# Key and value halves of the first projection strip trade PSUM banks, with the release bookkeeping and consumers moved to match

A Trainium2 kernel in raw Bass, reviewed for correctness before it was run.

## The reference

~~~python
import jax, jax.numpy as jnp
from jax import lax
import numpy as np
D_MODEL = 1024
BATCH = 1
SEQ = 512
DEPTH = 1
D_CONV = D_MODEL
CONV_WIDTH = 3
HEAD_DIM = 64
N_HEADS = D_MODEL // HEAD_DIM
N_KV_HEADS = N_HEADS // 8
GROUP = N_HEADS // N_KV_HEADS
WINDOW = 128
BLOCK = 128
N_BUCKETS = 32
MAX_DISTANCE = 128
D_FF = 4 * D_MODEL
EPS = 1e-6
NEG_INF = -1e30
Q_COLS = N_HEADS * HEAD_DIM
KV_COLS = N_KV_HEADS * HEAD_DIM
IN_COLS = 3 * D_CONV + Q_COLS + 2 * KV_COLS + 2 * D_MODEL
SPLITS = (D_CONV, 2 * D_CONV, 3 * D_CONV,
          3 * D_CONV + Q_COLS,
          3 * D_CONV + Q_COLS + KV_COLS,
          3 * D_CONV + Q_COLS + 2 * KV_COLS,
          3 * D_CONV + Q_COLS + 2 * KV_COLS + D_MODEL)
kernel_name = "hybrid_conv_swa_gated_block"
def rmsnorm(x, g):
    xf = x.astype(jnp.float32)
    y = xf * lax.rsqrt(jnp.mean(xf * xf, axis=-1, keepdims=True) + EPS)
    return (y * g.astype(jnp.float32)).astype(x.dtype)
def t5_causal_bucket(dist):
    n = np.maximum(dist, 0)
    max_exact = N_BUCKETS // 2
    ratio = np.log(np.maximum(n, max_exact).astype(np.float32) / max_exact) / np.log(MAX_DISTANCE / max_exact)
    large = max_exact + (ratio * (N_BUCKETS - max_exact)).astype(np.int32)
    large = np.minimum(large, N_BUCKETS - 1)
    return np.where(n < max_exact, n, large).astype(np.int32)
def short_conv(u, w):
    c = u.shape[-1]
    return lax.conv_general_dilated(
        u, w[:, None, :].astype(u.dtype), window_strides=(1,),
        padding=[(CONV_WIDTH - 1, 0)],
        dimension_numbers=("NWC", "WIO", "NWC"),
        feature_group_count=c)
def sliding_window_attention(q, k, v, sinks, rel_bias):
    b, t = q.shape[0], q.shape[1]
    nb = t // BLOCK
    qb = q.reshape(b, nb, BLOCK, N_KV_HEADS, GROUP, HEAD_DIM)
    pad = ((0, 0), (BLOCK, 0), (0, 0), (0, 0))
    kp = jnp.pad(k, pad).reshape(b, nb + 1, BLOCK, N_KV_HEADS, HEAD_DIM)
    vp = jnp.pad(v, pad).reshape(b, nb + 1, BLOCK, N_KV_HEADS, HEAD_DIM)
    kb = jnp.concatenate([kp[:, :-1], kp[:, 1:]], axis=2)
    vb = jnp.concatenate([vp[:, :-1], vp[:, 1:]], axis=2)
    s = jnp.einsum("bnqkgd,bnskd->bnkgqs", qb, kb).astype(jnp.float32) * (HEAD_DIM ** -0.5)
    qi = np.arange(BLOCK)[:, None]
    kj = np.arange(2 * BLOCK)[None, :]
    dist = qi + BLOCK - kj
    in_window = (dist >= 0) & (dist < WINDOW)
    bias = rel_bias.astype(jnp.float32)[t5_causal_bucket(dist)]
    bias = jnp.transpose(bias, (2, 0, 1)).reshape(N_KV_HEADS, GROUP, BLOCK, 2 * BLOCK)
    key_pos = np.arange(nb)[:, None] * BLOCK + kj - BLOCK
    mask = in_window[None] & (key_pos >= 0)[:, None, :]
    s = jnp.where(mask[:, None, None], s + bias, NEG_INF)
    sink = jnp.broadcast_to(sinks.astype(jnp.float32).reshape(N_KV_HEADS, GROUP, 1, 1),
                            s.shape[:-1] + (1,))
    p = jax.nn.softmax(jnp.concatenate([s, sink], axis=-1), axis=-1)[..., :-1]
    o = jnp.einsum("bnkgqs,bnskd->bnqkgd", p.astype(vb.dtype), vb)
    return o.reshape(b, t, N_HEADS * HEAD_DIM)
def setup_inputs(seed: int = 0) -> dict:
    key = jax.random.key(seed)
    ks = jax.random.split(key, 14)
    f32 = jnp.float32
    nrm = lambda k, shape, scale: jax.random.normal(k, shape, f32) * scale
    return {
        "x": nrm(ks[0], (BATCH, SEQ, D_MODEL), 1.0),
        "attn_norm_g": 1.0 + nrm(ks[1], (DEPTH, D_MODEL), 0.05),
        "w_in": nrm(ks[2], (DEPTH, D_MODEL, IN_COLS), D_MODEL ** -0.5),
        "conv_w": nrm(ks[3], (DEPTH, CONV_WIDTH, D_CONV), CONV_WIDTH ** -0.5),
        "w_conv_out": nrm(ks[4], (DEPTH, D_CONV, D_MODEL), D_CONV ** -0.5),
        "attn_sinks": nrm(ks[5], (DEPTH, N_HEADS), 0.5),
        "rel_bias": nrm(ks[6], (N_BUCKETS, N_HEADS), 0.5),
        "w_attn_out": nrm(ks[7], (DEPTH, Q_COLS, D_MODEL), Q_COLS ** -0.5),
        "w_o": nrm(ks[8], (DEPTH, D_MODEL, D_MODEL), D_MODEL ** -0.5),
        "mlp_norm_g": 1.0 + nrm(ks[9], (DEPTH, D_MODEL), 0.05),
        "w_up": nrm(ks[10], (DEPTH, D_MODEL, D_FF), D_MODEL ** -0.5),
        "w_down": nrm(ks[11], (DEPTH, D_FF, D_MODEL), D_FF ** -0.5),
        "final_norm_g": 1.0 + nrm(ks[12], (D_MODEL,), 0.05),
    }
def reference(x, attn_norm_g, w_in, conv_w, w_conv_out, attn_sinks, rel_bias, w_attn_out, w_o,
              mlp_norm_g, w_up, w_down, final_norm_g):
    b, t, _ = x.shape
    for l in range(DEPTH):
        h = rmsnorm(x, attn_norm_g[l])
        proj = h @ w_in[l]
        u_b, u_c, u_x, q, k, v, g_conv, g_attn = jnp.split(proj, SPLITS, axis=-1)
        y_conv = (u_b * short_conv(u_c * u_x, conv_w[l])) @ w_conv_out[l]
        attn = sliding_window_attention(
            q.reshape(b, t, N_HEADS, HEAD_DIM),
            k.reshape(b, t, N_KV_HEADS, HEAD_DIM),
            v.reshape(b, t, N_KV_HEADS, HEAD_DIM),
            attn_sinks[l], rel_bias)
        y_attn = attn @ w_attn_out[l]
        mixed = jax.nn.sigmoid(g_conv) * y_conv + jax.nn.sigmoid(g_attn) * y_attn
        x = x + mixed @ w_o[l]
        h2 = rmsnorm(x, mlp_norm_g[l])
        x = x + jnp.square(jax.nn.relu(h2 @ w_up[l])) @ w_down[l]
    return rmsnorm(x, final_norm_g)
_drawn_inputs = setup_inputs
def setup_inputs(seed=0):
    import zlib
    import numpy as np
    out = dict(_drawn_inputs(seed))
    spreads = {}
    factors = {'attn_sinks': 8.0}
    for name, (base, spread) in spreads.items():
        noise = np.random.default_rng([zlib.crc32(name.encode()), seed]).standard_normal(out[name].shape)
        drawn = base * np.exp(spread * noise) if base else spread * noise
        out[name] = __import__('jax').numpy.asarray(drawn.astype(out[name].dtype))
    for name, factor in factors.items():
        out[name] = (out[name] * factor).astype(out[name].dtype)
    return out
~~~

## The kernel before

This version passed the check below.

Parts that the change does not touch are left out, as marked.

~~~python
from contextlib import ExitStack
import numpy as np
import concourse.bass as bass
from concourse import mybir
F32 = mybir.dt.float32
F32R = mybir.dt.float32r
ALU = mybir.AluOpType
ACT = mybir.ActivationFunctionType
P = 128
D = 1024
T = 512
KT = D // P
TB = T // P
HEADS, KV, HD = 16, 2, 64
QUADS = 4
WINDOW, BUCKETS, MAX_DIST = 128, 32, 128
FF = 4 * D
EPS, NEG = 1e-6, -1e30
SCALE = HD ** -0.5
COL_B, COL_C, COL_X, COL_Q = 0, D, 2 * D, 3 * D
COL_KV = 4 * D
COL_GC = COL_KV + 2 * KV * HD
COL_GA = COL_GC + D
SC = 256
S_KV, S_Q = 0, 1
S_MIX = S_Q + 4
S_OUT = S_MIX + 3 * 4
S_WO = S_OUT + 4 * 4
S_MLP = S_WO + 4
STRIPS = S_MLP + 8 * 4
# ... lines 31 to 34 left out
    large = np.minimum(exact + (ratio * (BUCKETS - exact)).astype(np.int32), BUCKETS - 1)
    return np.where(n < exact, n, large)
def weight_slot(s):
    if s < S_MIX:
        return 0 if s == S_KV else (1, 2)[(s - S_Q) % 2]
    if s < S_OUT:
        return (1, 0, 2)[(s - S_MIX) % 3]
    return (1, 0, 2, 0)[(s - S_OUT) % 4]
def raw_slot(c):
    if c < 2 * S_Q:
        return 2 + c
    if c < 2 * S_MIX:
        return (c - 2 * S_Q) % 4
    if c < 2 * S_OUT:
        return (c - 2 * S_MIX) % 3
    return (0, 1, 3, 2)[(c - 2 * S_OUT) % 4]
def raw_uses(c):
    return sum(raw_slot(x) == raw_slot(c) for x in range(c + 1))
def raw_back(c):
    return next((d for d in range(1, c + 1) if raw_slot(c - d) == raw_slot(c)), None)
KINDS = (["kv"] + ["q"] * 4 + ["c", "x", "b"] * 4 + ["gc", "co", "ga", "ao"] * 4 + ["up"] * 16)
FREES = {"kv": "DA", "q": "DA", "c": "AA", "x": "DD", "b": "DD", "gc": "AA", "co": "DD", "ga": "AA",
         "ao": "DD", "up": "AA"}
def row_matrix(s):
    if S_WO <= s < S_MLP:
        return 0
    return (s - S_MLP) // 8 + 1 if s >= S_MLP and (s - S_MLP) % 8 >= 4 else None
def transposed_before(s):
    return sum(row_matrix(x) is None for x in range(s))
def frees(engine, half, t):
    return sum(FREES[KINDS[x]][half] == engine for x in range(t + 1))
class Pass:
    def __init__(self, reg, first, end):
        self.reg, self.first, self.end = reg, first, end
def at(f, x, step, it):
    if isinstance(it, int):
        return f(x + step * it)
    v = [f(x + step * i) for i in range(it.first, it.end)]
    slope = v[1] - v[0]
    assert all(b - a == slope for a, b in zip(v, v[1:]))
    return it.reg * slope + (v[0] - slope * it.first)
def keys_of(n):
    return ((1,), P) if isinstance(n, int) and n == 0 else ((0, 1), 0)
def index(it):
    return it if isinstance(it, int) else it.reg
def first_of(it):
    return it if isinstance(it, int) else it.first
def build(nc, x, attn_norm_g, w_in, conv_w, w_conv_out, attn_sinks, rel_bias, w_attn_out, w_o,
          mlp_norm_g, w_up, w_down, final_norm_g, out):
    ctx = ExitStack()
    with ctx:
        base = -(-nc.sbuf_base // 64) * 64
        top = [base]
        def place(name, shape, dt=F32, offset=None):
            size = 4 * int(np.prod(shape[1:]))
            if offset is None:
                offset = top[0]
                top[0] = -(-(offset + size) // 64) * 64
# ... lines 93 to 142 left out
        bias_rows = nc.dram_tensor("bias_rows", (HEADS, 3 * P), F32)
        bank = [ctx.enter_context(nc.psum_tensor(f"bank{i}", [P, T], F32)) for i in range(8)]
        B_SC, B_PT, B_PV, B_VT = 2, 4, 6, 7
        def sem(name):
            return ctx.enter_context(nc.semaphore(name))
# ... lines 148 to 184 left out
        def f32(ap):
            return ap.bitcast(F32)
        def cols(start, size):
            return bass.ds(start, size)
        block = ctx.enter_context(nc.Block())
        @block.sync
        def _(sp):
            def load_chunk(c, step, it, src):
                its = [it] if isinstance(it, int) else range(it.first, it.end)
                backs = [raw_back(c + step * i) for i in its]
# ... lines 195 to 198 left out
                dst = raw[n][:, :].rearrange("p (k n) -> p k n", k=src.shape[1])
                sp.dma_start(dst, src).then_inc(raw_in[n], 16)
            def load_t(s, step, it, w, col):
                v = w.rearrange("(k p) n -> p k n", p=P)
# ... lines 203 to 250 left out
            pool.wait_ge(ident_step, 2)
            g.affine_select(out=ident[:, :], in_=ident[:, :], compare_op=ALU.not_equal, fill=1.0, base=0,
                            pattern=[[-1, P]], channel_multiplier=1).then_inc(ident_step, 1)
            with nc.allow_non_contiguous_dma("a table of 32 x 16"):
                pool.dma_start(rbt[:, :], rel_bias.rearrange("b h -> h b")).then_inc(table_in, 16)
            pool.dma_start(sink[:, :], bass.AP(attn_sinks.tensor, 0, [[0, P], [1, HEADS]])).then_inc(table_in, 16)
            g.memset(ext[:, :], NEG).then_inc(ext_step, 1)
            pool.wait_ge(table_in, 16 * 2)
            pool.wait_ge(ext_step, 1)
            bucket = t5_bucket(np.arange(WINDOW))
            for b in range(BUCKETS):
                dist = np.flatnonzero(bucket == b)
                m0, n = 2 * P - 1 - int(dist[-1]), len(dist)
                g.tensor_copy(ext[:, m0:m0 + n], rbt[:, b:b + 1].to_broadcast([HEADS, n])).then_inc(ext_step, 1)
            for t in (pr[:, :, :, 0:P], f32(vs[:, 0, :, :, :]), tz[:, :, 0:2]):
                g.memset(t, 0.0).then_inc(zeroed, 1)
        N_ZEROED = 3
        @block.tensor
        def _(pe):
            mm = nc.tensor.matmul
            def transposed_strip(s, step, it, t, tstep, rhs, hooks={}, k_wait=None,
                                 bank_wait=None, by_chunk=False):
                first = first_of(it)
                w = wgt[weight_slot(s + step * first)][:, :, :].rearrange("p c (k n) -> p c k n", k=KT)
                quarters = [(j, e) for j in range(2) for e in range(2)]
                if by_chunk:
                    quarters = [(j, e) for e, j in quarters]
                for q, (j, e) in enumerate(quarters):
                    if e == 0 and t + tstep * first > 0:
                        who = FREES[KINDS[t - 1 + tstep * first]][j]
                        wait(pe, (free_act if who == "A" else free_dve)[j],
                             at(lambda v: frees(who, j, v), t - 1, tstep, it))
                    if e == 0 and bank_wait:
                        bank_wait(j)
                    if j == 0:
                        wait(pe, lo_ready, at(lambda v: 2 * v + e + 1, s, step, it))
                    for k in range(4 * e, 4 * e + 4):
                        if j == 0 and k_wait:
                            k_wait(k)
                        wh = w[:, 0, k, j * P:(j + 1) * P]
                        wl = w[:, 1, k, j * P:(j + 1) * P]
                        mm(bank[j][:, :], wh, rhs[:, 0, k, :], start=(k == 0), stop=False)
                        mm(bank[j][:, :], wh, rhs[:, 1, k, :], start=False, stop=False)
                        last = mm(bank[j][:, :], wl, rhs[:, 0, k, :], start=False, stop=(k == KT - 1))
                    if e == 1:
                        last.then_inc(half_ready[j], 1)
                    for f in hooks.get(q, ()):
                        f()
            def row_strip(s, step, it, m, ch, kh, lhs, k_wait=None, hooks={}):
                w = wgt[weight_slot(s + step * first_of(it))][:, :, :].rearrange("p c (k n) -> p c k n", k=4)
                for b in range(TB):
                    acc = bank[4 + b if ch == 0 else b]
                    if kh == 0 and (not isinstance(m, int) or m > 0):
                        wait(pe, row_free, 8 * (m - 1) + (4 * ch + b + 1))
                    for kk in range(4):
                        k = 4 * kh + kk
                        if b == 0 and kk % 2 == 0:
                            wait(pe, lo_ready, at(lambda v: 2 * v + kk // 2 + 1, s, step, it))
                        if b == 0 and k_wait:
                            k_wait(k)
                        lh = lhs[:, 0, k, b * P:(b + 1) * P]
                        ll = lhs[:, 1, k, b * P:(b + 1) * P]
                        mm(acc[:, :], lh, w[:, 0, kk, :], start=(k == 0), stop=False)
                        mm(acc[:, :], ll, w[:, 0, kk, :], start=False, stop=False)
                        last = mm(acc[:, :], lh, w[:, 1, kk, :], start=False, stop=(k == KT - 1))
                        if k == KT - 1:
                            last.then_inc(row_ready, 1)
                        elif kk == 3 and b == TB - 1:
                            last.then_inc(row_part, 1)
                    for f in hooks.get(b, ()):
                        f()
            def scores(n, qd):
                if qd == 0:
                    pe.wait_ge(free_dve[0], 1)
                    wait(pe, qs_ready, 2 * n + 2)
                wait(pe, logits, 4 * n + qd)
                kbs, lo = keys_of(n)
                keys = cols((n + kbs[0] - 1) * P, len(kbs) * P)
                for i in range(4):
                    head = 4 * qd + i
                    acc = bank[B_SC + i // 2][:, 256 * (i % 2) + lo:256 * (i % 2) + 256]
                    q = qs[:, head // 2, head % 2, :]
                    kg = head // (HEADS // KV)
                    mm(acc, q, khi[:, kg, keys], start=True, stop=False)
                    last = mm(acc, q, klo[:, kg, keys], start=False, stop=True)
                last.then_inc(qk_ready, 1)
            def transpose_probs(n, qd):
                wait(pe, p_ready, 4 * n + (qd + 1))
                wait(pe, pt_ready, 8 * n + 2 * qd)
                kbs, _ = keys_of(n)
                for kb in kbs:
                    for i in range(4):
                        c = 2 * (i % 2) + i // 2
                        last = nc.tensor.transpose(bank[B_PT + kb][:, c * P:(c + 1) * P],
                                                   pr[:, qd % 2, i, kb * P:(kb + 1) * P], ident[:, :])
                    last.then_inc(t_ready, 2 // len(kbs))
            def values(n, qd):
# ... lines 348 to 350 left out
                wait(pe, pv_out, 4 * n + qd)
                kg = qd // 2
                steps = [(kb, part) for kb in keys_of(n)[0] for part in range(2)]
                for e, (kb, part) in enumerate(steps):
                    last = mm(bank[B_PV][:, :], vs[:, kb, kg, :, :].rearrange("p a d -> p (a d)"), pt[:, part, kb, :],
                              start=(e == 0), stop=(e == len(steps) - 1))
                last.then_inc(pv_ready, 1)
            def x_transpose(b, k):
                return nc.tensor.transpose(bank[k][:, b * P:(b + 1) * P], xn[:, b, k * P:(k + 1) * P], ident[:, :])
            pe.wait_ge(ident_step, 3)
            for b in range(TB):
                pe.wait_ge(xn_ready, b + 1)
                for k in range(KT - 1):
                    x_transpose(b, k)
                if b == 0:
                    pe.wait_ge(rows_in, 16 * 3)
                    nc.tensor.transpose(bank[KT - 1][:, 0:5 * KT], prow[:, :],
                                        ident[0:5 * KT, 0:5 * KT]).then_inc(par_t, 1)
                    continue
                if b == 1:
                    pe.wait_ge(par_ready, 1)
                    x_transpose(0, KT - 1).then_inc(xt_ready, 1)
                x_transpose(b, KT - 1).then_inc(xt_ready, 1)
            def first_tile(k):
                pe.wait_ge(h_ready, k + 1)
            transposed_strip(S_KV, 0, 0, 0, 0, h, k_wait=first_tile, by_chunk=True)
            def value_transposes():
                pe.wait_ge(free_act[1], 1)
                for b in range(TB):
                    last = nc.tensor.transpose(bank[B_VT][:, b * P:(b + 1) * P], ty[:, 1, b * P:(b + 1) * P],
                                               ident[:, :])
                last.then_inc(vt_done, 1)
            with pe.Fori(0, 2) as i:
                it = Pass(i, 0, 2)
                transposed_strip(S_Q, 2, it, 1, 2, h)
                transposed_strip(S_Q + 1, 2, it, 2, 2, h)
            value_transposes()
            def mixer_block(n, it, before):
                def on(f, m, qd):
                    return lambda: f(m, qd)
                prev = before is not None
                transposed_strip(S_MIX, 3, it, 5, 3, h, hooks={
                    1: [on(values, before, 2)] if prev else [],
                    2: [on(scores, n, 0)] + ([on(transpose_probs, before, 3)] if prev else [])})
                transposed_strip(S_MIX + 1, 3, it, 6, 3, h, hooks={
                    0: ([on(values, before, 3)] if prev else []) + [on(scores, n, 1)],
                    2: [on(transpose_probs, n, 0)],
                    3: [on(scores, n, 2)]})
                transposed_strip(S_MIX + 2, 3, it, 7, 3, h, hooks={
# ... lines 400 to 402 left out
                    3: [on(values, n, 1), on(transpose_probs, n, 2)]})
            mixer_block(0, 0, None)
            with pe.Fori(1, TB) as n:
                mixer_block(n, Pass(n, 1, TB), n - 1)
            def branch_group(it, hooks={}):
                transposed_strip(S_OUT, 4, it, 17, 4, h, hooks=hooks)
                transposed_strip(S_OUT + 1, 4, it, 18, 4, ysplit,
                                 k_wait=lambda k: pe.wait_ge(sp_ready, k // 4 + 1) if k % 4 == 0 else None)
                transposed_strip(S_OUT + 2, 4, it, 19, 4, h)
                transposed_strip(S_OUT + 3, 4, it, 20, 4, asplit,
                                 k_wait=lambda k: pe.wait_ge(sp_ready, k // 4 + 3) if k % 4 == 0 else None)
            branch_group(0, {1: [lambda: values(3, 2), lambda: transpose_probs(3, 3)], 3: [lambda: values(3, 3)]})
            with pe.Fori(1, 4) as j:
# ... lines 416 to 426 left out
            def rt(b, ch):
                return lambda: residual_transposes(b, ch)
            row_strip(S_WO, 0, 0, 0, 0, 0, mix, k_wait=lambda k: pe.wait_ge(mix_ready, k + 1))
            row_strip(S_WO + 1, 0, 0, 0, 0, 1, mix, k_wait=lambda k: pe.wait_ge(mix_ready, k + 1))
            row_strip(S_WO + 2, 0, 0, 0, 1, 0, mix, hooks={1: [rt(0, 0), rt(1, 0)], 2: [rt(2, 0), rt(3, 0)]})
            row_strip(S_WO + 3, 0, 0, 0, 1, 1, mix, hooks={1: [rt(0, 1)], 2: [rt(1, 1)], 3: [rt(2, 1)]})
            def mlp_quarter(it, hooks={}):
                for u in range(4):
                    transposed_strip(S_MLP + u, 8, it, 33 + u, 4, h, hooks=hooks if u == 0 else {},
                                     by_chunk=isinstance(it, int) and u == 0,
                                     k_wait=lambda k: pe.wait_ge(h2_ready, k + 1) if u == 0 else None,
                                     bank_wait=lambda j: pe.wait_ge(row_free, index(it) * 8 + (5 + j))
                                     if u == 0 else None)
                for u in range(4):
                    row_strip(S_MLP + 4 + u, 8, it, index(it) + 1, u // 2, u % 2, hid,
                              k_wait=lambda k: pe.wait_ge(hid_ready, index(it) * 8 + (k + 1)) if u < 2 else None)
            mlp_quarter(0, {0: [rt(3, 1)]})
            with pe.Fori(1, 4) as i:
                mlp_quarter(Pass(i, 1, 4))
        @block.scalar
        def _(act):
            a = nc.scalar.activation
            def slot_free(s, step, it):
# ... lines 450 to 452 left out
                m = row_matrix(s1)
                if m is None:
                    wait(act, half_ready[1], at(lambda v: transposed_before(v) + 1, s, step, it))
                elif (s1 - S_WO) % 2 == 0:
                    wait(act, row_part, at(lambda v: 2 * row_matrix(v) + (v - S_WO) % 4 // 2 + 1, s, step, it))
                else:
                    wait(act, row_ready, at(lambda v: 8 * row_matrix(v) + 4 * ((v - S_WO) % 4 // 2) + 4, s, step, it))
            def hi_chunks(s, step=0, it=0, chunks=(0, 1)):
                s1 = s + step * first_of(it)
                for e in chunks:
# ... lines 463 to 466 left out
                    a(wgt[weight_slot(s1)][:, 0, 1024 * e:1024 * e + 1024], raw[raw_slot(c1)][:, :],
                      ACT.Copy).then_inc(hi_ready, 1)
            act.dma_start(prow[0:KT, :], attn_norm_g.rearrange("a (k p) -> (a k) p", p=P)).then_inc(rows_in, 16)
            act.dma_start(prow[KT:2 * KT, :], mlp_norm_g.rearrange("a (k p) -> (a k) p", p=P)).then_inc(rows_in, 16)
            act.dma_start(prow[2 * KT:5 * KT, :], conv_w.rearrange("a t (k p) -> (a t k) p", p=P)).then_inc(rows_in, 16)
            scratch = tz[:, :, :].rearrange("p a n -> p (a n)")[:, 0:D]
            act.wait_ge(ident_step, 2)
            a(rms[:, 0, 0:1], eps[:, :], ACT.Sqrt)
            for b in range(TB):
                act.wait_ge(x_in[b], 16)
                a(ta[:, :, :].rearrange("p a n -> p (a n)"), xn[:, b, :], ACT.Square, accum_out=ssq[:, b:b + 1]).then_inc(sq_done, 1)
                act.wait_ge(sq_done, b + 1)
                a(rms[:, 0, b:b + 1], ssq[:, b:b + 1], ACT.Sqrt, bias=eps[:, :], scale=1.0 / D).then_inc(root_done, 1)
            hi_chunks(S_KV, chunks=(0,))
            act.wait_ge(par_ready, 1)
            act.wait_ge(xt_ready, TB)
            for k in range(KT):
                if k == KT // 2:
                    hi_chunks(S_KV, chunks=(1,))
                a(h[:, 0, k, :], bank[k][:, :], ACT.Copy, scale=pcol[:, g1 + k:g1 + k + 1]).then_inc(h_hi, 1)
            hi_chunks(S_Q)
            act.wait_ge(half_ready[0], 1)
            for kg in range(KV):
                for up in range(2):
                    a(khi[HD * up:HD * up + HD, kg, :], bank[0][HD * kg:HD * kg + HD, :], ACT.Copy,
                      scale=SCALE).then_inc(k_hi, 1)
            act.wait_ge(half_ready[1], 1)
            a(ty[:, 1, :], bank[1][:, :], ACT.Copy).then_inc(free_act[1], 1)
            with act.Fori(0, 2) as i:
                for e in range(2):
                    hi_chunks(S_Q + 1 + e, 2, Pass(i, 0, 2))
                    act.wait_ge(half_ready[1], i * 2 + (2 + e))
                    a(qa[:, cols(i * 4 + (2 * e + 1), 1), :], bank[1][:, :].rearrange("p (a n) -> p a n", a=1),
                      ACT.Copy).then_inc(free_act[1], 1)
            def stage_queries(n):
                wait(act, qk_ready, 4 * n)
                act.wait_ge(free_dve[0], frees("D", 0, S_MIX - 1))
                act.wait_ge(free_act[1], frees("A", 1, S_MIX - 1))
                for par in range(2):
                    half = slice(HD * par, HD * par + HD)
                    a(qs[half, :, par, ::-1], qa[half, :, cols(n * P, P)], ACT.Copy).then_inc(qs_hi, 1)
            def stage_values(n):
                if isinstance(n, int):
                    act.wait_ge(v_ready, 1)
                wait(act, pv_ready, 4 * n)
                kbs, _ = keys_of(n)
                blocks = cols(n + kbs[0] - 1, len(kbs))
                a(vs[:, kbs[0]:2, :, 0, :], vnat[:, blocks, :].rearrange("p b (g d) -> p b g d", g=KV),
                  ACT.Copy).then_inc(vs_hi, 1)
            def exponentials(n, qd):
                wait(act, shift_ready, 4 * n + (qd + 1))
# ... lines 518 to 522 left out
            def probs_hi(n, qd):
                wait(act, pv_ready, 4 * n + qd)
                kbs, _ = keys_of(n)
                for kb in kbs:
                    wait(act, t_ready, 8 * n + (2 * qd + kb + 1))
                    a(pt[:, 0, kb, :], bank[B_PT + kb][:, :], ACT.Copy).then_inc(pt_hi, 2 // len(kbs))
            def lo_share(n, qd):
                wait(act, pv_ready, 4 * n + (qd + 1))
                a(pv_low[:, :], bank[B_PV][HD:2 * HD, :], ACT.Copy).then_inc(low_out, 1)
            def mixer_block(n, it, before):
                if before is not None:
                    probs_hi(before, 2)
                stage_queries(n)
# ... lines 536 to 538 left out
                for j in range(2):
                    act.wait_ge(half_ready[j], at(lambda v: v + 1, 5, 3, it))
                    a(ta[:, j, :], bank[j][:, :], ACT.Copy).then_inc(free_act[j], 1)
                    if j == 0 and before is not None:
                        probs_hi(before, 3)
# ... lines 544 to 557 left out
            with act.Fori(1, TB) as n:
                mixer_block(n, Pass(n, 1, TB), n - 1)
            def split(dst, src, e):
                a(dst[:, 0, 4 * e:4 * e + 4, :], src[:, 4 * e:4 * e + 4, :], ACT.Copy).then_inc(sp_hi, 1)
            def gate(j, t, it):
                used = at(lambda v: frees("D", j, v - 1), t, 4, it)
                act.wait_ge(half_ready[j], at(lambda v: v + 1, t, 4, it))
                act.wait_ge(free_dve[j], used)
                a(ta[:, j, :], bank[j][:, :], ACT.Sigmoid).then_inc(free_act[j], 1)
            def branch_group(it, first):
                if first:
                    probs_hi(3, 2)
                hi_chunks(S_OUT + 1, 4, it)
                if first:
                    act.wait_ge(free_dve[1], frees("D", 1, 16))
                    act.wait_ge(vs_ready, TB)
                    act.wait_ge(logits, QUADS * TB)
# ... lines 575 to 592 left out
                for j in range(2):
                    act.wait_ge(mix_f, index(it) * 2 + (j + 1))
                    a(mix[:, 0, cols(index(it) * 2 + j, 1), :], ty[:, j:j + 1, :], ACT.Copy).then_inc(mix_hi, 1)
            branch_group(0, True)
            with act.Fori(1, 4) as j:
                branch_group(Pass(j, 1, 4), False)
            a(rms3[:, 1, 0:1], eps[:, :], ACT.Sqrt)
            def norm_hi(ch):
                act.wait_ge(rt_ready, TB * (ch + 1))
                for f in range(4):
                    k = 4 * ch + f
                    a(h[:, 0, k, :], bank[4 + f][:, :], ACT.Copy, scale=pcol[:, g2 + k:g2 + k + 1]).then_inc(h2_hi, 1)
            hi_chunks(S_WO + 1)
            act.wait_ge(half_ready[1], transposed_before(S_WO))
            act.dma_start(res[:, :, :], x.rearrange("(b p) n -> p b n", p=P)).then_inc(res_in, 16)
            act.dma_start(gfin[:, :], bass.AP(final_norm_g.tensor, 0, [[0, P], [1, D]])).then_inc(res_in, 16)
# ... lines 609 to 612 left out
            norm_hi(1)
            def mlp_quarter(it, first=False, last=False):
                for u in range(4):
                    hi_chunks(S_MLP + u + 1, 8, it)
                    for j in range(2):
                        act.wait_ge(half_ready[j], at(lambda v: v + 1, 33 + u, 4, it))
                        a(ta[:, j, :], bank[j][:, :], ACT.Relu).then_inc(free_act[j], 1)
                        act.wait_ge(sqr, index(it) * 8 + (2 * u + j + 1))
                        a(hid[:, 0, 2 * u + j, :], ty[:, j, :], ACT.Copy).then_inc(hid_hi, 1)
                    if first and u == 0:
                        for b in range(TB):
                            act.wait_ge(ss2_ready, b) if b else None
                            a(scratch, res[:, b, :], ACT.Square, accum_out=ss2[:, b:b + 1]).then_inc(ss2_ready, 1)
                for u in range(4):
# ... lines 627 to 636 left out
                    if last and u == 3:
                        act.wait_ge(root3_part, 1)
                        for b in range(TB):
# ... lines 640 to 646 left out
                            act.wait_ge(fin_step, b + 1)
                            a(res[:, b, 0:512], res[:, b, 0:512], ACT.Copy, scale=rms3[:, 2, b:b + 1]).then_inc(out_left, 1)
            mlp_quarter(0, first=True)
            with act.Fori(1, 3) as i:
                mlp_quarter(Pass(i, 1, 3))
            mlp_quarter(3, last=True)
        @block.vector
        def _(dve):
# ... lines 655 to 661 left out
                                    f32(w[:, 0, 1024 * e:1024 * e + 1024]), ALU.subtract).then_inc(lo_ready, 1)
            for b in range(TB):
                dve.wait_ge(root_done, b + 1)
                v.reciprocal(rms[:, 1, b:b + 1], rms[:, 0, b:b + 1]).then_inc(rms_step, 1)
                dve.wait_ge(rms_step, b + 1)
                v.tensor_scalar(xn[:, b, :], xn[:, b, :], rms[:, 1, b:b + 1], None, ALU.mult).then_inc(xn_ready, 1)
                if b == 1:
                    dve.wait_ge(par_t, 1)
                    v.tensor_copy(pcol[:, :], bank[KT - 1][:, 0:5 * KT]).then_inc(par_ready, 1)
            lo_chunks(S_KV, chunks=(0,))
            for k in range(KT):
                if k == KT // 2:
                    lo_chunks(S_KV, chunks=(1,))
                dve.wait_ge(h_hi, k + 1)
                v.scalar_tensor_tensor(out=h[:, 1, k, :], in0=bank[k][:, :], scalar=pcol[:, g1 + k:g1 + k + 1],
                                       in1=f32(h[:, 0, k, :]), op0=ALU.mult, op1=ALU.subtract).then_inc(h_ready, 1)
            lo_chunks(S_Q)
            for kg in range(KV):
                src = slice(HD * kg, HD * kg + HD)
                dve.wait_ge(k_hi, 2 * kg + 2)
                for up in range(2):
                    i = v.scalar_tensor_tensor(out=klo[HD * up:HD * up + HD, kg, :], in0=bank[0][src, :],
                                               scalar=SCALE, in1=f32(khi[src, kg, :]), op0=ALU.mult,
                                               op1=ALU.subtract)
            i.then_inc(free_dve[0], 1)
            with dve.Fori(0, 2) as i:
                for e in range(2):
                    lo_chunks(S_Q + 1 + e, 2, Pass(i, 0, 2))
                    dve.wait_ge(half_ready[0], i * 2 + (2 + e))
                    v.tensor_copy(qa[:, cols(i * 4 + 2 * e, 1), :], bank[0][:, :].rearrange("p (a n) -> p a n", a=1)
                                  ).then_inc(free_dve[0], 1)
            dve.wait_ge(vt_done, 1)
            v.tensor_copy(vnat[:, :, :], bank[B_VT][:, :].rearrange("p (b n) -> p b n", b=TB)).then_inc(v_ready, 1)
            def stage_queries(n):
                for par in range(2):
                    half, other = slice(HD * par, HD * par + HD), slice(HD - HD * par, 2 * HD - HD * par)
                    wait(dve, qs_hi, 2 * n + (par + 1))
                    v.tensor_tensor(qs[other, :, par, ::-1], qa[half, :, cols(n * P, P)], f32(qs[half, :, par, ::-1]),
                                    ALU.subtract).then_inc(qs_ready, 1)
            def stage_values(n):
                wait(dve, vs_hi, n + 1)
                for kb in keys_of(n)[0]:
                    i = v.tensor_tensor(vs[:, kb, :, 1, :],
                                        vnat[:, cols(n + kb - 1, 1), :].rearrange("p b (g d) -> p (b g) d", g=KV),
                                        f32(vs[:, kb, :, 0, :]), ALU.subtract)
                i.then_inc(vs_ready, 1)
            def add_bias(n, qd):
# ... lines 709 to 717 left out
                wait(dve, logits, 4 * n + (qd + 1))
                v.tensor_scalar(neg_m[:, qd % 2, :], top_m[:, qd % 2, :], -1.0, None, ALU.mult)
                v.tensor_tensor(snk_d[:, qd % 2, :], sink[:, 4 * qd:4 * qd + 4], top_m[:, qd % 2, :],
                                ALU.subtract).then_inc(shift_ready, 1)
# ... lines 722 to 746 left out
            def conv(n, it, j):
                dve.wait_ge(half_ready[j], at(lambda w: w + 1, 6, 3, it))
                dve.wait_ge(free_act[j], at(lambda w: frees("A", j, w), 5, 3, it))
                v.tensor_tensor(tz[:, j, 2:T + 2], bank[j][:, :], ta[:, j, :], ALU.mult).then_inc(free_dve[j], 1)
                dve.wait_ge(free_dve[j], at(lambda w: frees("D", j, w), 6, 3, it))
                def tap(i):
                    return pcol[:, cols(n * 2 + (j + (2 + i) * KT), 1)]
                v.tensor_scalar(ty[:, j, :], tz[:, j, 2:T + 2], tap(2), None, ALU.mult).then_inc(conv1, 1)
                for i in (1, 0):
                    dve.wait_ge(conv1, n * 6 + (3 * j + 2 - i))
                    v.scalar_tensor_tensor(out=ty[:, j, :], in0=tz[:, j, i:T + i], scalar=tap(i), in1=ty[:, j, :],
                                           op0=ALU.mult, op1=ALU.add).then_inc(conv1, 1)
            def conv_gate(n, it, j):
                dve.wait_ge(half_ready[j], at(lambda w: w + 1, 7, 3, it))
                wait(dve, conv1, n * 6 + (3 * j + 3))
                v.tensor_tensor(y[:, cols(n * 2 + j, 1), :], bank[j][:, :].rearrange("p (a n) -> p a n", a=1),
                                ty[:, j:j + 1, :], ALU.mult).then_inc(free_dve[j], 1)
            def mixer_block(n, it, before):
                first = before is None
# ... lines 766 to 797 left out
            with dve.Fori(1, TB) as n:
                mixer_block(n, Pass(n, 1, TB), n - 1)
            def split(dst, src, e, done):
                dve.wait_ge(sp_hi, done + 1)
                v.tensor_tensor(dst[:, 1, 4 * e:4 * e + 4, :], src[:, 4 * e:4 * e + 4, :],
                                f32(dst[:, 0, 4 * e:4 * e + 4, :]), ALU.subtract).then_inc(sp_ready, 1)
            def branch_group(it, first):
# ... lines 805 to 818 left out
                for j in range(2):
                    dve.wait_ge(half_ready[j], at(lambda w: w + 1, 18, 4, it))
                    dve.wait_ge(free_act[j], at(lambda w: frees("A", j, w), 17, 4, it))
                    v.tensor_tensor(tz[:, j, 0:T], bank[j][:, :], ta[:, j, :], ALU.mult).then_inc(free_dve[j], 1)
                lo_chunks(S_OUT + 3, 4, it)
                lo_chunks(S_OUT + 4, 4, it)
                for j in range(2):
                    dve.wait_ge(half_ready[j], at(lambda w: w + 1, 20, 4, it))
                    dve.wait_ge(free_act[j], at(lambda w: frees("A", j, w), 19, 4, it))
                    v.tensor_tensor(ty[:, j, :], bank[j][:, :], ta[:, j, :], ALU.mult).then_inc(free_dve[j], 1)
                    dve.wait_ge(free_dve[j], at(lambda w: frees("D", j, w), 20, 4, it))
                    v.tensor_tensor(ty[:, j, :], ty[:, j, :], tz[:, j, 0:T], ALU.add).then_inc(mix_f, 1)
                    dve.wait_ge(mix_f, i * 2 + (j + 1))
                    dve.wait_ge(mix_hi, i * 2 + (j + 1))
                    v.tensor_tensor(mix[:, 1, cols(i * 2 + j, 1), :], ty[:, j:j + 1, :],
                                    f32(mix[:, 0, cols(i * 2 + j, 1), :]), ALU.subtract).then_inc(mix_ready, 1)
            branch_group(0, True)
            with dve.Fori(1, 4) as j:
# ... lines 837 to 843 left out
            def add_mixers(ch):
                for b in range(TB):
                    dve.wait_ge(row_ready, 4 * ch + b + 1)
                    r = res[:, b, 512 * ch:512 * ch + 512]
                    v.tensor_tensor(r, bank[4 + b if ch == 0 else b][:, :], r, ALU.add).then_inc(row_free, 1)
            lo_chunks(S_WO + 1)
            dve.wait_ge(res_in, 32)
# ... lines 851 to 862 left out
            def final_norm(b):
# ... lines 864 to 867 left out
                v.scalar_tensor_tensor(out=r, in0=r, scalar=rms3[:, 2, b:b + 1], in1=gfin[:, 512:D],
                                       op0=ALU.mult, op1=ALU.mult).then_inc(out_right, 1)
            def mlp_quarter(it, first=False, last=False):
                i = index(it)
                for u in range(4):
                    lo_chunks(S_MLP + u + 1, 8, it)
                    for j in range(2):
                        dve.wait_ge(free_act[j], at(lambda w: frees("A", j, w), 33 + u, 4, it))
                        v.tensor_tensor(ty[:, j, :], ta[:, j, :], ta[:, j, :], ALU.mult).then_inc(sqr, 1)
                        wait(dve, sqr, i * 8 + (2 * u + j + 1))
                        wait(dve, hid_hi, i * 8 + (2 * u + j + 1))
# ... lines 879 to 903 left out
INPUTS = ["x", "attn_norm_g", "w_in", "conv_w", "w_conv_out", "attn_sinks", "rel_bias", "w_attn_out", "w_o",
          "mlp_norm_g", "w_up", "w_down", "final_norm_g"]
def kernel(**inputs):
# ... lines 907 to 910 left out
    for name in INPUTS:
        v = np.ascontiguousarray(inputs[name])
        arrays[f"in_{name}"] = v
        t = nc.dram_tensor(f"in_{name}", v.shape, mybir.dt.from_np(v.dtype), kind="ExternalInput").ap()
        drop = name in ("x", "w_in", "w_conv_out", "w_attn_out", "w_o", "w_up", "w_down")
        args.append(t.rearrange("a b c -> (a b) c") if drop else t)
    result = nc.dram_tensor("out_0", (1, T, D), F32, kind="ExternalOutput").ap()
# ... lines 918 to 921 left out
~~~

## The change

The first strip projects K and V together. The change computes V into bank 0 and K into bank 1, so ScalarE can copy V out as soon as the first half finishes and then turn to the two-step key split. A `swapped` flag on `transposed_strip` picks the weight columns. The release table `FREES`, the key and value consumers on ScalarE and VectorE, and the PE waits for staged keys and values all follow the new banks.

~~~diff
--- before.py
+++ after.py
@@ -52,9 +52,9 @@
     return sum(raw_slot(x) == raw_slot(c) for x in range(c + 1))
 def raw_back(c):
     return next((d for d in range(1, c + 1) if raw_slot(c - d) == raw_slot(c)), None)
 KINDS = (["kv"] + ["q"] * 4 + ["c", "x", "b"] * 4 + ["gc", "co", "ga", "ao"] * 4 + ["up"] * 16)
-FREES = {"kv": "DA", "q": "DA", "c": "AA", "x": "DD", "b": "DD", "gc": "AA", "co": "DD", "ga": "AA",
+FREES = {"kv": "AD", "q": "DA", "c": "AA", "x": "DD", "b": "DD", "gc": "AA", "co": "DD", "ga": "AA",
          "ao": "DD", "up": "AA"}
 def row_matrix(s):
     if S_WO <= s < S_MLP:
         return 0
@@ -268,9 +268,9 @@
         @block.tensor
         def _(pe):
             mm = nc.tensor.matmul
             def transposed_strip(s, step, it, t, tstep, rhs, hooks={}, k_wait=None,
-                                 bank_wait=None, by_chunk=False):
+                                 bank_wait=None, by_chunk=False, swapped=False):
                 first = first_of(it)
                 w = wgt[weight_slot(s + step * first)][:, :, :].rearrange("p c (k n) -> p c k n", k=KT)
                 quarters = [(j, e) for j in range(2) for e in range(2)]
                 if by_chunk:
@@ -286,10 +286,10 @@
                         wait(pe, lo_ready, at(lambda v: 2 * v + e + 1, s, step, it))
                     for k in range(4 * e, 4 * e + 4):
                         if j == 0 and k_wait:
                             k_wait(k)
-                        wh = w[:, 0, k, j * P:(j + 1) * P]
-                        wl = w[:, 1, k, j * P:(j + 1) * P]
+                        half = cols((1 - j if swapped else j) * P, P)
+                        wh, wl = w[:, 0, k, half], w[:, 1, k, half]
                         mm(bank[j][:, :], wh, rhs[:, 0, k, :], start=(k == 0), stop=False)
                         mm(bank[j][:, :], wh, rhs[:, 1, k, :], start=False, stop=False)
                         last = mm(bank[j][:, :], wl, rhs[:, 0, k, :], start=False, stop=(k == KT - 1))
                     if e == 1:
@@ -320,9 +320,9 @@
                     for f in hooks.get(b, ()):
                         f()
             def scores(n, qd):
                 if qd == 0:
-                    pe.wait_ge(free_dve[0], 1)
+                    pe.wait_ge(free_dve[1], 1)
                     wait(pe, qs_ready, 2 * n + 2)
                 wait(pe, logits, 4 * n + qd)
                 kbs, lo = keys_of(n)
                 keys = cols((n + kbs[0] - 1) * P, len(kbs) * P)
@@ -372,11 +372,11 @@
                     x_transpose(0, KT - 1).then_inc(xt_ready, 1)
                 x_transpose(b, KT - 1).then_inc(xt_ready, 1)
             def first_tile(k):
                 pe.wait_ge(h_ready, k + 1)
-            transposed_strip(S_KV, 0, 0, 0, 0, h, k_wait=first_tile, by_chunk=True)
+            transposed_strip(S_KV, 0, 0, 0, 0, h, k_wait=first_tile, by_chunk=True, swapped=True)
             def value_transposes():
-                pe.wait_ge(free_act[1], 1)
+                pe.wait_ge(free_act[0], 1)
                 for b in range(TB):
                     last = nc.tensor.transpose(bank[B_VT][:, b * P:(b + 1) * P], ty[:, 1, b * P:(b + 1) * P],
                                                ident[:, :])
                 last.then_inc(vt_done, 1)
@@ -485,14 +485,14 @@
                     hi_chunks(S_KV, chunks=(1,))
                 a(h[:, 0, k, :], bank[k][:, :], ACT.Copy, scale=pcol[:, g1 + k:g1 + k + 1]).then_inc(h_hi, 1)
             hi_chunks(S_Q)
             act.wait_ge(half_ready[0], 1)
+            a(ty[:, 1, :], bank[0][:, :], ACT.Copy).then_inc(free_act[0], 1)
+            act.wait_ge(half_ready[1], 1)
             for kg in range(KV):
                 for up in range(2):
-                    a(khi[HD * up:HD * up + HD, kg, :], bank[0][HD * kg:HD * kg + HD, :], ACT.Copy,
+                    a(khi[HD * up:HD * up + HD, kg, :], bank[1][HD * kg:HD * kg + HD, :], ACT.Copy,
                       scale=SCALE).then_inc(k_hi, 1)
-            act.wait_ge(half_ready[1], 1)
-            a(ty[:, 1, :], bank[1][:, :], ACT.Copy).then_inc(free_act[1], 1)
             with act.Fori(0, 2) as i:
                 for e in range(2):
                     hi_chunks(S_Q + 1 + e, 2, Pass(i, 0, 2))
                     act.wait_ge(half_ready[1], i * 2 + (2 + e))
@@ -679,12 +679,12 @@
             for kg in range(KV):
                 src = slice(HD * kg, HD * kg + HD)
                 dve.wait_ge(k_hi, 2 * kg + 2)
                 for up in range(2):
-                    i = v.scalar_tensor_tensor(out=klo[HD * up:HD * up + HD, kg, :], in0=bank[0][src, :],
+                    i = v.scalar_tensor_tensor(out=klo[HD * up:HD * up + HD, kg, :], in0=bank[1][src, :],
                                                scalar=SCALE, in1=f32(khi[src, kg, :]), op0=ALU.mult,
                                                op1=ALU.subtract)
-            i.then_inc(free_dve[0], 1)
+            i.then_inc(free_dve[1], 1)
             with dve.Fori(0, 2) as i:
                 for e in range(2):
                     lo_chunks(S_Q + 1 + e, 2, Pass(i, 0, 2))
                     dve.wait_ge(half_ready[0], i * 2 + (2 + e))
~~~

## The check

The check is the build for the chip, then a run in the instruction-level simulator with its race detector on. The run must end, and the outputs must be finite and agree with the reference within bounds. The ways it can end:

A. it passes
B. a data race: two accesses to the same memory (SBUF, PSUM or DRAM) that nothing orders, a PSUM bank conflict among them
C. a semaphore race: a wait that different increments can meet, or an increment or clear that is not ordered with a wait and can change what the wait sees
D. deadlock or hang: instructions wait on each other for ever, whether the build finds the cycle, the simulator stops, or the run times out
E. NaN or inf turns up in an output or on the way
F. wrong values: finite, but they differ from the reference by more than the check allows
G. a read of memory that was never written or still holds another tile's data, or an access out of bounds
H. the build refuses the kernel: no space, an operand or instruction that the hardware rules do not allow, or a check of the builder such as low-precision accumulation
I. the chip stops the program with an error

## The review, before the run

**Column choice and consumers.** With `swapped=True`, `half = cols((1 - j if swapped else j) * P, P)` gives columns 128..255 (V) for bank 0 and 0..127 (K) for bank 1. ScalarE copies `bank[0]` to `ty[:, 1, :]` and builds `khi` from `bank[1]`. VectorE builds `klo` from `bank[1]`. Shapes, partitions and the `SCALE` factor are unchanged. The layout is right.

**Start of the strip.** Banks 0 and 1 still hold transposed x. `first_tile` waits `h_ready` up to 4 before the first write to bank 1, so both readers of that bank are done. Safe.

**Hard-coded waits.** `scores` now waits `free_dve[1] >= 1`, which the last `klo` instruction raises. `value_transposes` waits `free_act[0] >= 1`, which the V copy raises. Both are right.

**Table-derived totals.** After strips 0..4, `free_act[0]` is 1, `free_dve[0]` is 4, `free_act[1]` is 4 and `free_dve[1]` is 1. `stage_queries` waits for `frees("D", 0, 4)` = 4 and `frees("A", 1, 4)` = 4, both reachable. The first mixer strip sees strip 4 (`q`) before it and waits for 4. `conv` asks `free_act[0] >= 2` and `free_act[1] >= 5` at n = 0, which match.

**Deadlock.** PE strip 1 needs `free_act[0]` and `free_dve[1]`. Those need `half_ready` from strip 0 and `k_hi`. There is no cycle.

**The q loop on PE.** This place deserves the least trust. `transposed_strip(S_Q, 2, it, 1, 2, h)` runs in `pe.Fori(0, 2)`, so it covers t = 1 and t = 3. The engine whose release it awaits is chosen once, at build time: `who = FREES[KINDS[t - 1 + tstep * first]][j]`. With `first` = 0 this is `KINDS[0]`, `kv`.

The predecessor of t = 1 is strip 0 (`kv`), but the predecessor of t = 3 is strip 2 (`q`). Formerly both rows were `"DA"`, so one choice served both trips. Now `kv` is `"AD"` and `q` is `"DA"`.

- j = 0: `who` = A, and `at` evaluates `frees("A", 0, 0)` = 1 and `frees("A", 0, 2)` = 1. The slope is 0, so its assertion holds. Both trips wait `free_act[0] >= 1`. Trip 1 needed `free_dve[0] >= 2`.
- j = 1: `who` = D, with 1 and 1 again. Both trips wait `free_dve[1] >= 1`. Trip 1 needed `free_act[1] >= 2`.

**Does another edge cover t = 3?** PE's other wait is `lo_ready >= 7`, the first low chunk of strip 3. In the VectorE loop at i = 0, e = 1, the order is `lo_chunks(S_Q + 2)`, which is strip 3, then `half_ready[0] >= 3`, then the copy of bank 0 into `qa`. Both low chunks (7 and 8) precede that copy, so neither orders it before PE.

ScalarE has the same shape: `hi_chunks` for strip 3, then `half_ready[1] >= 3`, then the bank 1 copy. Strip 3's weights therefore imply neither copy of strip 2's results.

PE's `start=(k == 0)` matmul of strip 3 can overwrite bank 0 while VectorE still has strip 2's queries to read, and likewise bank 1 against ScalarE. If weights arrive slowly, PE starts right after low chunk 7 while VectorE still has chunk 8 and the copy ahead. The PSUM page of the Trainium skill says such engine overlap in one bank and quadrant is a collision that hardware does not arbitrate.

**Other strips.** t = 2 and t = 4 both follow `q`: `free_dve[0] >= 1` then 3, `free_act[1] >= 1` then 3. Correct. The mixer, branch and MLP loops peel their first trip, so their `who` is constant within each loop.

**Build and numerics.** `cols` with integer arguments is already used to index `khi`. A zero-slope register expression is a small build risk. Arithmetic is unchanged; wrong queries could follow from the overwrite, but the race detector should report the unordered access first.

Chances: A 4%, B 87%, C 2%, D 1%, E 0.5%, F 3%, G 0.5%, H 1.5%, I 0.5%.

Forecast: B.

## The result

The version failed with a data race.

~~~text
PsumBankConflict: PSUM bank conflict (core 0): PE WRITE(bank0) and the earlier DVE READ(bank0) both use PSUM bank 0, partitions 0-31, and nothing orders them: the earlier instruction is DVE instruction #31 and engine PE is only synchronized with DVE instructions through #29. Two engines may not access one 2048-byte PSUM bank within the same 32-partition quadrant at the same time, reads included and whether or not their bytes overlap (here partitions 0-127 on DVE and 0-127 on PE): the bank is one single-ported RAM per partition and the hardware does not arbitrate. On trn2 the NEFF runs to completion and NRT reports TRAINIUM_NC_ERROR_TYPE_PSUM_COLLISION (NRT_EXEC_COMPLETED_WITH_ERR, code 1004), a colliding read can return corrupted data and a colliding Activation or DVE write is mostly dropped; measured for every pairing of a PE write, an Activation read or write and a DVE read or write in one block, clean across quadrants and across banks. Order the two with a semaphore wait, or put them on different banks. (neuron-cc's scheduler fences such pairs, in a pass concourse does not run; Tile serializes the accesses to each PSUM bank.)
Prior Instruction I-3877 : DVE TensorCopy out=[dt.float32@qa_57_set:R[DVE_tmp_3884][[4096, 128], [1, 512]]] in=[dt.float32@bank0_set:[[512, 128], [1, 512]]]  update:S[free_dve0]++1
Current Instruction I-612 :  PE Matmult wait:S[lo_ready]>=R[PE_tmp_609] out=[dt.float32@bank0_set:[[512, 128], [1, 512]]] in=[dt.float32r@h_56_set:[[8192, 128], [1, 512]], dt.float32r@wgt1_54_set:[[4096, 128], [1, 128]]] start_tensor_calc=True stop_tensor_calc=False tile_size=(128, 128) tile_position=(0, 0) 
~~~

## The repair

A later version passed the same check. Against the failing version:

~~~diff
--- before.py
+++ after.py
@@ -47,19 +47,19 @@
         return (c - 2 * S_Q) % 4
     if c < 2 * S_OUT:
         return (c - 2 * S_MIX) % 3
     return (0, 1, 3, 2)[(c - 2 * S_OUT) % 4]
 def raw_uses(c):
     return sum(raw_slot(x) == raw_slot(c) for x in range(c + 1))
 def raw_back(c):
     return next((d for d in range(1, c + 1) if raw_slot(c - d) == raw_slot(c)), None)
 KINDS = (["kv"] + ["q"] * 4 + ["c", "x", "b"] * 4 + ["gc", "co", "ga", "ao"] * 4 + ["up"] * 16)
-FREES = {"kv": "AD", "q": "DA", "c": "AA", "x": "DD", "b": "DD", "gc": "AA", "co": "DD", "ga": "AA",
+FREES = {"kv": "AD", "q": "AD", "c": "AA", "x": "DD", "b": "DD", "gc": "AA", "co": "DD", "ga": "AA",
          "ao": "DD", "up": "AA"}
 def row_matrix(s):
     if S_WO <= s < S_MLP:
         return 0
     return (s - S_MLP) // 8 + 1 if s >= S_MLP and (s - S_MLP) % 8 >= 4 else None
 def transposed_before(s):
     return sum(row_matrix(x) is None for x in range(s))
 def frees(engine, half, t):
     return sum(FREES[KINDS[x]][half] == engine for x in range(t + 1))
@@ -489,25 +489,25 @@
             a(ty[:, 1, :], bank[0][:, :], ACT.Copy).then_inc(free_act[0], 1)
             act.wait_ge(half_ready[1], 1)
             for kg in range(KV):
                 for up in range(2):
                     a(khi[HD * up:HD * up + HD, kg, :], bank[1][HD * kg:HD * kg + HD, :], ACT.Copy,
                       scale=SCALE).then_inc(k_hi, 1)
             with act.Fori(0, 2) as i:
                 for e in range(2):
                     hi_chunks(S_Q + 1 + e, 2, Pass(i, 0, 2))
-                    act.wait_ge(half_ready[1], i * 2 + (2 + e))
-                    a(qa[:, cols(i * 4 + (2 * e + 1), 1), :], bank[1][:, :].rearrange("p (a n) -> p a n", a=1),
-                      ACT.Copy).then_inc(free_act[1], 1)
+                    act.wait_ge(half_ready[0], i * 2 + (2 + e))
+                    a(qa[:, cols(i * 4 + 2 * e, 1), :], bank[0][:, :].rearrange("p (a n) -> p a n", a=1),
+                      ACT.Copy).then_inc(free_act[0], 1)
             def stage_queries(n):
                 wait(act, qk_ready, 4 * n)
-                act.wait_ge(free_dve[0], frees("D", 0, S_MIX - 1))
-                act.wait_ge(free_act[1], frees("A", 1, S_MIX - 1))
+                act.wait_ge(free_dve[1], frees("D", 1, S_MIX - 1))
+                act.wait_ge(free_act[0], frees("A", 0, S_MIX - 1))
                 for par in range(2):
                     half = slice(HD * par, HD * par + HD)
                     a(qs[half, :, par, ::-1], qa[half, :, cols(n * P, P)], ACT.Copy).then_inc(qs_hi, 1)
             def stage_values(n):
                 if isinstance(n, int):
                     act.wait_ge(v_ready, 1)
                 wait(act, pv_ready, 4 * n)
                 kbs, _ = keys_of(n)
                 blocks = cols(n + kbs[0] - 1, len(kbs))
@@ -681,21 +681,21 @@
                 dve.wait_ge(k_hi, 2 * kg + 2)
                 for up in range(2):
                     i = v.scalar_tensor_tensor(out=klo[HD * up:HD * up + HD, kg, :], in0=bank[1][src, :],
                                                scalar=SCALE, in1=f32(khi[src, kg, :]), op0=ALU.mult,
                                                op1=ALU.subtract)
             i.then_inc(free_dve[1], 1)
             with dve.Fori(0, 2) as i:
                 for e in range(2):
                     lo_chunks(S_Q + 1 + e, 2, Pass(i, 0, 2))
-                    dve.wait_ge(half_ready[0], i * 2 + (2 + e))
-                    v.tensor_copy(qa[:, cols(i * 4 + 2 * e, 1), :], bank[0][:, :].rearrange("p (a n) -> p a n", a=1)
-                                  ).then_inc(free_dve[0], 1)
+                    dve.wait_ge(half_ready[1], i * 2 + (2 + e))
+                    v.tensor_copy(qa[:, cols(i * 4 + (2 * e + 1), 1), :],
+                                  bank[1][:, :].rearrange("p (a n) -> p a n", a=1)).then_inc(free_dve[1], 1)
             dve.wait_ge(vt_done, 1)
             v.tensor_copy(vnat[:, :, :], bank[B_VT][:, :].rearrange("p (b n) -> p b n", b=TB)).then_inc(v_ready, 1)
             def stage_queries(n):
                 for par in range(2):
                     half, other = slice(HD * par, HD * par + HD), slice(HD - HD * par, 2 * HD - HD * par)
                     wait(dve, qs_hi, 2 * n + (par + 1))
                     v.tensor_tensor(qs[other, :, par, ::-1], qa[half, :, cols(n * P, P)], f32(qs[half, :, par, ::-1]),
                                     ALU.subtract).then_inc(qs_ready, 1)
             def stage_values(n):
~~~

## Which parts matter

Each of these was run through the same check:

- only the part of the repair at lines 56 to 56 (from `FREES = {"kv": "AD", "q": "DA", "c": "AA", "x": "DD", "b": "DD", "gc":`) of the failing version: deadlocked ("DeadlockException: Deadlock detected! / simulate(): machine quiescent with 5 timeline(s) still parked — deadlock: /   core 0 I-146: parked on SemWait { wait: SyncWait { sync_type: semaphore, id: 115, ant_name: Some("lo_ready"), wait_mode: sem_ge_reg, wait_value: None, wait_reg: Some("SP_tmp_143") }, receive_overhead_ns: 0 }")
- only the part of the repair at lines 498 to 504 (from `act.wait_ge(half_ready[1], i * 2 + (2 + e))`) of the failing version: failed with a data race ("PsumBankConflict: PSUM bank conflict (core 0): DVE READ(bank0) and the earlier Activation READ(bank0) both use PSUM bank 0, partitions 0-31, and nothing orders them: the earlier instruction is Activation instruction #32 and engine DVE is only synchronized with Activation instructions through #31. Two engines may not access one 2048-byte PSUM bank within the same 32-partition quadrant at the same time, reads included and whether or not their bytes overlap (here partitions 0-127 on Activation and 0-127 on DVE): the bank is one single-ported RAM per partiti")
- only the part of the repair at lines 690 to 692 (from `dve.wait_ge(half_ready[0], i * 2 + (2 + e))`) of the failing version: failed with a data race ("PsumBankConflict: PSUM bank conflict (core 0): DVE READ(bank1) and the earlier Activation READ(bank1) both use PSUM bank 1, partitions 0-31, and nothing orders them: the earlier instruction is Activation instruction #32 and engine DVE is only synchronized with Activation instructions through #31. Two engines may not access one 2048-byte PSUM bank within the same 32-partition quadrant at the same time, reads included and whether or not their bytes overlap (here partitions 0-127 on Activation and 0-127 on DVE): the bank is one single-ported RAM per partiti")
- the repair without its part at lines 56 to 56 (from `FREES = {"kv": "AD", "q": "DA", "c": "AA", "x": "DD", "b": "DD", "gc":`) of the failing version: deadlocked ("DeadlockException: Deadlock detected! / simulate(): machine quiescent with 5 timeline(s) still parked — deadlock: /   core 0 I-146: parked on SemWait { wait: SyncWait { sync_type: semaphore, id: 115, ant_name: Some("lo_ready"), wait_mode: sem_ge_reg, wait_value: None, wait_reg: Some("SP_tmp_143") }, receive_overhead_ns: 0 }")
- the repair without its part at lines 498 to 504 (from `act.wait_ge(half_ready[1], i * 2 + (2 + e))`) of the failing version: failed with a data race ("PsumBankConflict: PSUM bank conflict (core 0): DVE READ(bank1) and the earlier Activation READ(bank1) both use PSUM bank 1, partitions 0-31, and nothing orders them: the earlier instruction is Activation instruction #32 and engine DVE is only synchronized with Activation instructions through #31. Two engines may not access one 2048-byte PSUM bank within the same 32-partition quadrant at the same time, reads included and whether or not their bytes overlap (here partitions 0-127 on Activation and 0-127 on DVE): the bank is one single-ported RAM per partiti")
- the repair without its part at lines 690 to 692 (from `dve.wait_ge(half_ready[0], i * 2 + (2 + e))`) of the failing version: failed with a data race ("PsumBankConflict: PSUM bank conflict (core 0): DVE READ(bank0) and the earlier Activation READ(bank0) both use PSUM bank 0, partitions 0-31, and nothing orders them: the earlier instruction is Activation instruction #32 and engine DVE is only synchronized with Activation instructions through #31. Two engines may not access one 2048-byte PSUM bank within the same 32-partition quadrant at the same time, reads included and whether or not their bytes overlap (here partitions 0-127 on Activation and 0-127 on DVE): the bank is one single-ported RAM per partiti")

## Why

The fault is in the PE's q loop, where `transposed_strip(S_Q, 2, it, 1, 2, h)` serves strips 1 and 3 with one set of instructions. The releasing engine is a Python choice made at build time from the first trip: `who = FREES[KINDS[t - 1 + tstep * first]][j]`. With `first` = 0 that reads `KINDS[0]`, which is `kv`. Strip 3 follows strip 2, which is a `q`.

Before the change both rows were `"DA"`, so the choice held for both trips. The change made `kv` `"AD"` and left `q` `"DA"`. For bank 0 the wait became `free_act[0] >= frees("A", 0, 0)` = 1 on the first trip and `frees("A", 0, 2)` = 1 on the second. The V copy out of bank 0 had already met it. The copy of strip 2 by VectorE raises `free_dve[0]` to 2, and PE never waits for that before strip 3.

The only other wait at the head of strip 3 is `lo_ready >= 2 * 3 + 0 + 1` = 7. Counting VectorE from the printed lines:

- four reciprocals, four scalings and the `pcol` copy: 9
- the first kv low chunk: 10
- eight h residuals and the second kv chunk: 19
- the two chunks of `lo_chunks(S_Q)`: 21
- four `klo`: 25
- loop trip 0, e = 0: chunks 26 and 27, copy 28
- loop trip 0, e = 1: chunks 29 and 30, copy 31

This takes one instruction per low chunk, as the visible end of `lo_chunks` suggests. Number 29 is then low chunk 7 and number 31 is the copy of strip 2 from bank 0. That is the message's "only synchronized with DVE instructions through #29" against "DVE instruction #31". The matmul named reads `wgt1`, the slot `weight_slot(3)` gives.

Bank 1 had the same hole by the same arithmetic: PE waits `free_dve[1] >= 1` twice and not for the ScalarE copy of strip 2. The run stopped at bank 0, so this is not run.

The repair makes the rows agree again by giving `q` `"AD"`. Bank 0 then waits `free_act[0]` >= 1 and then 3, and bank 1 waits `free_dve[1]` >= 1 and then 3. To make that table true, ScalarE must copy bank 0 and VectorE bank 1, each raising its own release. The `qa` rows follow the banks, so the data are unchanged. The missing wait now exists, so this is a cure.

The runs of parts show all three places to be needed together:

- With the table alone, PE before strip 2 wants `free_act[0] >= 2`. Only the V copy has raised it. ScalarE's next raise lies in its mixer, behind its own loop wait `half_ready[1] >= 3`, which PE raises only at the end of strip 2. That run deadlocked.
- Without the table, PE before strip 2 wants `free_dve[0] >= 1`. VectorE's first raise of it lies after its loop, behind `half_ready[1] >= 3`. That run deadlocked too.
- With only one of the two engines moved, ScalarE and VectorE copy the same bank with nothing between them, and the runs report two reads in conflict.

The tool prints only a parked `lo_ready` wait in the deadlocks, so those two cycles are read from the code.

The waits in `stage_queries` moved with the ScalarE part and were not tried apart from it. The `swapped` flag, the swapped V and K consumers and the hard-coded waits stay in the passing version, so they are not at fault. Peeling the PE loop's first trip, so that strip 3 picks its engine from `KINDS[2]`, should also work without touching the consumers; not run.

## On a chip

Yes, depending on timing: the Trainium skill's page "PSUM — Partial Sum Buffer" says a PE write and a VectorE read in one bank and quadrant at the same time end in error 1004 with corrupted reads. From the code, if PE's first matmuls of strip 3 have already overwritten bank 0, VectorE copies the wrong strip's values into `qa` even where the two accesses do not overlap. No chip run is shown.

## The review in hindsight

The review was right, and it named the pair of instructions that the tool reported. The deciding step was: "The engine whose release it awaits is chosen once, at build time", followed by putting both trips beside it: "The predecessor of t = 1 is strip 0 (`kv`), but the predecessor of t = 3 is strip 2 (`q`)."

It then did not stop at a missing wait. It asked whether `lo_ready >= 7` could stand in for it, and found that both low chunks of strip 3 come before the copy of strip 2 on VectorE. That is what separates a redundant wait from a race, and it agrees with the tool's #29 and #31.

It also saw that the assertion in `at` holds on the mistake, with 1 and 1 giving a slope of 0; over two trips that assertion compares the one difference with itself, so no pair of values could fail it. The build risk it gave to that zero slope did not come about in this run.

## What to carry to other kernels

When a loop body is emitted once for several trips, look for every choice made in Python from the first trip and check that it holds for the later ones, above all on the first trip's special predecessor. Changing one row of a table that tells who releases a buffer can break a loop that relied on two rows being equal. After finding a wrong wait, look for another edge that covers the same pair, and compare the order on the producing engine. Ownership tables and the copies they describe have to move together: here the partial moves deadlocked or raced.
